# A change to a kernel

A Trainium2 kernel in raw Bass. Each change is traced through the code before it is run; then its result is given, and at the end why.

## The inputs

From the reference program:

~~~python
D_MODEL = 1024
BATCH = 1
SEQ = 256
DEPTH = 2
D_RNN = D_MODEL
RG_HEADS = 4
RG_BLOCK = D_RNN // RG_HEADS
RG_CONV_WIDTH = 4
RG_C = 8.0
D_CONV = D_MODEL
CONV_KERNEL = 31
D_FF = D_MODEL * 7 // 2
N_EXPERTS = 8
TOP_K = 2
D_FF_EXPERT = D_MODEL * 7 // 2
RMS_EPS = 1e-6
LN_EPS = 1e-5
kernel_name = "hybrid_rglru_conformer_moe_trunk"
_drawn_inputs = setup_inputs
def setup_inputs(seed: int = 0) -> dict:
    key = jax.random.key(seed)
    ks = jax.random.split(key, 32)
    f32 = jnp.float32
    n_even = (DEPTH + 1) // 2
    n_odd = DEPTH // 2
    def nrm(k, shape, fan_in):
        return jax.random.normal(k, shape, f32) * (fan_in ** -0.5)
    def small(k, shape, scale=0.02):
        return jax.random.normal(k, shape, f32) * scale
    u = jax.random.uniform(ks[11], (n_even, D_RNN), f32, minval=0.9, maxval=0.999)
    rec_lambda = jnp.log(u) - jnp.log1p(-u)
    return {
        "x": jax.random.normal(ks[0], (BATCH, SEQ, D_MODEL), f32),
        "norm_mix": 1.0 + small(ks[1], (DEPTH, D_MODEL)),
        "norm_ffn": 1.0 + small(ks[2], (DEPTH, D_MODEL)),
        "norm_out": 1.0 + small(ks[3], (D_MODEL,)),
        "rec_w_in": nrm(ks[4], (n_even, D_MODEL, 2 * D_RNN), D_MODEL),
        "rec_conv_w": nrm(ks[5], (n_even, RG_CONV_WIDTH, D_RNN), RG_CONV_WIDTH),
        "rec_conv_b": small(ks[6], (n_even, D_RNN)),
        "rec_gate_a_w": nrm(ks[7], (n_even, RG_HEADS, RG_BLOCK, RG_BLOCK), RG_BLOCK),
        "rec_gate_a_b": small(ks[8], (n_even, RG_HEADS, RG_BLOCK)),
        "rec_gate_x_w": nrm(ks[9], (n_even, RG_HEADS, RG_BLOCK, RG_BLOCK), RG_BLOCK),
        "rec_gate_x_b": small(ks[10], (n_even, RG_HEADS, RG_BLOCK)),
        "rec_lambda": rec_lambda,
        "rec_w_out": nrm(ks[12], (n_even, D_RNN, D_MODEL), D_RNN),
        "ffn_w_gate_up": nrm(ks[13], (n_even, D_MODEL, 2 * D_FF), D_MODEL),
        "ffn_w_down": nrm(ks[14], (n_even, D_FF, D_MODEL), D_FF),
        "cnv_w_pw1": nrm(ks[15], (n_odd, D_MODEL, 2 * D_CONV), D_MODEL),
        "cnv_b_pw1": small(ks[16], (n_odd, 2 * D_CONV)),
        "cnv_dw_w": nrm(ks[17], (n_odd, CONV_KERNEL, D_CONV), CONV_KERNEL),
        "cnv_dw_b": small(ks[18], (n_odd, D_CONV)),
        "cnv_ln_g": 1.0 + small(ks[19], (n_odd, D_CONV)),
        "cnv_ln_b": small(ks[20], (n_odd, D_CONV)),
        "cnv_w_pw2": nrm(ks[21], (n_odd, D_CONV, D_MODEL), D_CONV),
        "cnv_b_pw2": small(ks[22], (n_odd, D_MODEL)),
        "moe_router": nrm(ks[23], (n_odd, D_MODEL, N_EXPERTS), D_MODEL),
        "moe_w_gate_up": nrm(ks[24], (n_odd, N_EXPERTS, D_MODEL, 2 * D_FF_EXPERT), D_MODEL),
        "moe_w_down": nrm(ks[25], (n_odd, N_EXPERTS, D_FF_EXPERT, D_MODEL), D_FF_EXPERT),
    }
def setup_inputs(seed=0):
    import zlib
    import numpy as np
    out = dict(_drawn_inputs(seed))
    spreads = {}
    factors = {'norm_out': 27.07,
     'rec_gate_a_b': 8.0,
     'rec_gate_x_b': 8.0,
     'cnv_ln_b': 2.967,
     'cnv_b_pw1': 3.46,
     'cnv_dw_b': 2.718,
     'cnv_ln_g': 2.818}
    for name, (base, spread) in spreads.items():
        noise = np.random.default_rng([zlib.crc32(name.encode()), seed]).standard_normal(out[name].shape)
        drawn = base * np.exp(spread * noise) if base else spread * noise
        out[name] = __import__('jax').numpy.asarray(drawn.astype(out[name].dtype))
    for name, factor in factors.items():
        out[name] = (out[name] * factor).astype(out[name].dtype)
    return out
~~~

## The kernel

This version passes the check below. Parts that the changes do not touch are left out, as marked.

~~~python
import concourse.bass as bass
from concourse import mybir
from contextlib import ExitStack
F32 = mybir.dt.float32
F32R = mybir.dt.float32r
I32 = mybir.dt.int32
ACT = mybir.ActivationFunctionType
ALU = mybir.AluOpType
AX = mybir.AxisListType
P = 128
D = 1024
SEQ = 256
TT = SEQ // P
KT = D // P
FF = D * 7 // 2
NC = 512
NB = FF // NC
HEADS = 4
NE = 8
REC_TAPS = 4
DW_TAPS = 31
RMS_EPS = 1e-6
LN_EPS = 1e-5
RAW = 6
PARTS = 3
UNIT = 2048
BLOCK_UNITS = 6
EXPERT_UNITS = NB * BLOCK_UNITS
V_MIX, V_FFN, V_CW, V_CB, V_GA, V_GX, V_LAM = 0, 2, 4, 8, 9, 10, 11
V_PW, V_DW, V_DWB, V_LNG, V_LNB = 12, 14, 45, 46, 47
NV = 48
U_IN = 0
U_GATES = 6
U_Y1 = 8
U_OUT = 10
U_FFN = 14
U_PW1 = U_FFN + EXPERT_UNITS
U_PW2 = U_PW1 + 8
U_MOE = U_PW2 + 4
N_UNITS = U_MOE + NE * EXPERT_UNITS
TURN_BANKS = ((0, 1, 2, 3), (0, 2, 1, 3), (4, 6, 5, 7))
LAST_BANKS = (6, 0)
PE_TAPS = 14
def build(nc, A, out):
    ctx = ExitStack()
    with ctx:
        def sem(name):
            return ctx.enter_context(nc.semaphore(name))
        def sb(name, shape, dt=F32, stack=ctx):
            return stack.enter_context(nc.sbuf_tensor(name, shape, dt))
# ... lines 51 to 54 left out
        ident = sb("ident", [P, P])
# ... lines 56 to 61 left out
        xt_hi = sb("xt_hi", [P, KT, SEQ], F32R)
# ... lines 63 to 79 left out
            sil = sb("sil", [P, TT, NC], F32, s)
# ... lines 81 to 125 left out
        ps = ctx.enter_context(nc.psum_tensor("ps", [P, 8, NC], F32))
        unit_landed = [sem(f"unit_landed{i}") for i in range(RAW)]
        hi_ready, lo_ready, units_used = sem("hi_ready"), sem("lo_ready"), sem("units_used")
# ... lines 129 to 159 left out
        m_sil, m_hid, m_t, m_hthi, m_htlo = (sem(n) for n in (
            "m_sil", "m_hid", "m_t", "m_hthi", "m_htlo"))
# ... lines 162 to 165 left out
        def tile4(ap):
            return ap.rearrange("(k p) n -> p k n", p=P)
        def slot4(t, s):
            return t[:, s, :].rearrange("p (k n) -> p k n", k=4)
        def half(mat, kh, col):
            return tile4(mat[kh * NC:(kh + 1) * NC, col:col + NC])
# ... lines 172 to 187 left out
            def load(base, src, rounds=0):
                slot_n = base % RAW
                if base >= RAW:
                    sp_.wait_ge(lo_ready, base - (RAW - 1) + RAW * rounds)
                dst = raw[:, slot_n, :].rearrange("p (k n) -> p k n", k=src.shape[1])
                sp_.dma_start(dst, src).then_inc(unit_landed[slot_n], 16)
            for n, src in enumerate(rec_units):
                load(n, src)
            def ffn_gate_up(side, kh, j):
                return tile4(ffn_gu[kh * NC:(kh + 1) * NC, bass.ds(side * FF + NC * j, NC)])
            def ffn_down(j, c):
                return tile4(ffn_dn[bass.ds(NC * j, NC), c * NC:(c + 1) * NC])
# ... lines 200 to 208 left out
            def gate_up(e, j, k):
                col = (k // 2) * FF
                return moe_gu[bass.ds(e, 1), (k % 2) * NC:(k % 2 + 1) * NC, bass.ds(col + NC * j, NC)].rearrange(
                    "e (k p) n -> p (e k) n", p=P)
            def down(s, c):
                return tile4(moe_dn[bass.ds(s * NC, NC), c * NC:(c + 1) * NC])
            def expert_step(e, j, first):
                s = NB * e + j
                for k in range(BLOCK_UNITS):
                    load(first - 2 + k, gate_up(e, j, k) if k < 4 else down(s - 1, k - 4), s)
            def expert_weights(first):
                for k in range(4):
                    load(first + k, gate_up(0, 0, k))
                with sp_.Fori(1, NB) as j:
                    expert_step(0, j, first)
                with sp_.Fori(1, NE) as e:
                    with sp_.Fori(0, NB) as j:
                        expert_step(e, j, first)
                for c in range(2):
                    load(first + NE * EXPERT_UNITS - 2 + c, down(NE * NB - 1, c))
# ... lines 229 to 239 left out
        def _(pool):
            nc.gpsimd.memset(ident[:], 0.0).then_inc(pool_step, 1)
            pool.wait_ge(pool_step, 1)
            nc.gpsimd.affine_select(out=ident[:], in_=ident[:], compare_op=ALU.not_equal, fill=1.0, base=0,
# ... lines 244 to 246 left out
            def root_of_var(n):
                pool.wait_ge(var_ready, n + 1)
                nc.gpsimd.tensor_tensor(rstd[:], var[:], mhalf[:], ALU.pow).then_inc(rstd_ready, 1)
# ... lines 250 to 266 left out
            nc.gpsimd.iota(iota[:], [[1, 2 * P]], base=0, channel_multiplier=0,
                           allow_small_or_imprecise_dtypes=True).then_inc(consts, 1)
            pool.wait_ge(pool_step, 3)
            nc.gpsimd.affine_select(out=earlier[:], in_=earlier[:], compare_op=ALU.is_ge, fill=0.0, base=-1,
# ... lines 271 to 275 left out
        def _(act):
# ... lines 277 to 279 left out
            def link(ins):
                steps[0] += 1
                ins.then_inc(act_step, 1)
                act.wait_ge(act_step, steps[0])
            def split_hi(base, rounds=0):
                slot_n, part = base % RAW, base % PARTS
                act.wait_ge(unit_landed[slot_n], 16 * (base // RAW + 1) + 16 * rounds)
                if base >= PARTS:
                    act.wait_ge(units_used, base - (PARTS - 1) + RAW * rounds)
                nc.scalar.activation(w_hi[:, part, :], raw[:, slot_n, :], ACT.Copy).then_inc(hi_ready, 1)
            def half_squares(c, keep):
                for t in range(TT):
                    s = slice(c * NC, (c + 1) * NC)
                    nc.scalar.activation(keep[:, t, s], res[:, t, s], ACT.Square, scale=D ** -0.5,
                                         accum_out=ss[:, c, t:t + 1]).then_inc(squares, 1)
            def norm_square(n, keep):
                for c in range(2):
                    if n:
                        act.wait_ge(res_ready, 2 * (n - 1) + c + 1)
                    elif c == 0:
                        act.wait_ge(x_landed, 32)
                    half_squares(c, keep)
            def norm_hi(n, vrow):
                act.wait_ge(colv_ready, 1)
                for k in range(KT):
                    act.wait_ge(norm_t, 4 * n + k // 2 + 1)
                    nc.scalar.activation(xt_hi[:, k, :], ps[:, TURN_BANKS[n][k // 2], (k % 2) * SEQ:(k % 2 + 1) * SEQ], ACT.Copy,
                                         scale=colv[:, k, vrow:vrow + 1]).then_inc(xt_hi_ready, 1)
# ... lines 308 to 314 left out
            def x_evac(g):
                act.wait_ge(units_used, 2 * g + 2)
                b = 4 - 4 * g
                nc.scalar.activation(xpad[:, 4 * g:4 * g + 4, REC_TAPS - 1:], ps[:, b:b + 4, 0:SEQ], ACT.Copy).then_inc(x_out, 1)
            def xc_round(g):
                act.wait_ge(conv_done, g + 1)
                nc.scalar.activation(xc_hi[:, 4 * g:4 * g + 4, :], xc[:, 4 * g:4 * g + 4, :], ACT.Copy).then_inc(xc_hi_r, 1)
            def y_evac(g, used):
                act.wait_ge(units_used, used)
                b = 4 - 4 * g
                nc.scalar.activation(yb[:, 4 * g:4 * g + 4, :], ps[:, b:b + 4, 0:SEQ], ACT.Gelu_apprx_tanh).then_inc(y_out, 1)
            def gate_evac(g, dst, bank, vrow, ready):
                for k in range(4 * g, 4 * g + 4):
                    nc.scalar.activation(dst[:, k, :], ps[:, bank + k // 2, (k % 2) * SEQ:(k % 2 + 1) * SEQ], ACT.Sigmoid,
                                         bias=colv[:, k, vrow:vrow + 1]).then_inc(ready, 1)
# ... lines 330 to 369 left out
            def silu_gates(j, gate_done):
                act.wait_ge(units_used, gate_done)
                for t in range(TT):
                    nc.scalar.activation(sil[:, t, :], ps[:, 2 * t, :], ACT.Silu, scale=rstd[:, t:t + 1]).then_inc(f_sil, 1)
            def round_hidden(j):
                for t in range(TT):
                    act.wait_ge(f_t, TT * j + t + 1)
                    nc.scalar.activation(ht_hi[:, t, :, :], ps[:, 2 * t + 1, :].rearrange("p (q n) -> p q n", q=4),
                                         ACT.Copy).then_inc(f_hthi, 1)
# ... lines 379 to 445 left out
            def expert_pass(p, first):
                n0, s0 = p * NE, p * NE * NB
                y0, a0 = p * (NE + 1), p * TT * (NE + 1)
                def tokens_in(n, between=None):
                    if not isinstance(n, int) or n > 0:
                        act.wait_ge(units_used, RAW * (NB * n - 1) + first + 2)
                    for h in range(2):
                        if h and between is not None:
                            split_hi(between)
                        act.wait_ge(gathered, 2 * n + h + 1 + 2 * p * (NE + 1))
                        nc.scalar.activation(xe_hi[:, 4 * h:4 * h + 4, :].rearrange("p k n -> p (k n)"),
                                             ps[:, 6 + h, :], ACT.Copy).then_inc(xe_hi_r, 1)
                def silu(s, gate_done):
                    act.wait_ge(units_used, gate_done)
                    if not isinstance(s, int):
                        act.wait_ge(m_hid, s0 + s)
                    nc.scalar.activation(sil[:, 0, :], ps[:, 0, :], ACT.Silu).then_inc(m_sil, 1)
                def round_hidden(s):
                    act.wait_ge(m_t, s0 + 1 + s)
                    nc.scalar.activation(ht_hi[:, 0, :, :].rearrange("p q n -> p (q n)"), ps[:, 2, :],
                                         ACT.Copy).then_inc(m_hthi, 1)
                def round_output(e, used):
                    act.wait_ge(units_used, used)
                    nc.scalar.activation(ye_hi[:, :], ps[:, 4:6, :].rearrange("p b n -> p (b n)"), ACT.Copy).then_inc(ye_hi_r, 1)
                def keep_place(e, scattered_before):
                    if scattered_before is not None:
                        act.wait_ge(scattered, scattered_before)
                    act.wait_ge(pick_t, e + 1 + p * (NE + 1))
                    nc.scalar.activation(place_e[:, :, :].rearrange("p t n -> p (t n)"), ps[:, 3, 0:TT * P],
                                         ACT.Copy).then_inc(place_r, 1)
                def step(e, j, output_of_last=False):
                    s = NB * e + j
                    for k in (0, 1):
                        split_hi(first - 2 + k, s)
                    if output_of_last:
                        round_output(e - 1, first - 2 + RAW * s)
                    for k in (2, 3):
                        split_hi(first - 2 + k, s)
                    silu(s, first + RAW * s)
                    round_hidden(s - 1)
                    for k in (4, 5):
                        split_hi(first - 2 + k, s)
                split_hi(first), split_hi(first + 1)
                tokens_in(0, between=first + 2)
                split_hi(first + 3)
                silu(0, first + 2)
                with act.Fori(1, 2) as j:
                    step(0, j)
                keep_place(0, None)
                with act.Fori(2, NB) as j:
                    step(0, j)
                tokens_in(1)
                with act.Fori(1, NE) as e:
                    step(e, 0)
                    step(e, 1, output_of_last=True)
                    keep_place(e, a0 + TT * e)
                    with act.Fori(2, NB) as j:
                        step(e, j)
                    tokens_in(e + 1)
                last = first + NE * EXPERT_UNITS - 2
# ... lines 506 to 513 left out
            crowd = act.value_load(most[0:1, 0:1], min_val=0, max_val=SEQ)
            with act.If(crowd > P):
                expert_pass(1, N_UNITS)
            act.wait_ge(moe_over, 1)
# ... lines 518 to 521 left out
        def _(dve):
            steps = [0]
            def link(ins):
                steps[0] += 1
                ins.then_inc(dve_step, 1)
                dve.wait_ge(dve_step, steps[0])
            def split_lo(base, rounds=0):
                slot_n, part = base % RAW, base % PARTS
                dve.wait_ge(hi_ready, base + 1 + RAW * rounds)
                nc.vector.tensor_tensor(w_lo[:, part, :], raw[:, slot_n, :], w_hi[:, part, :].bitcast(F32),
                                        ALU.subtract).then_inc(lo_ready, 1)
            def mean_square(n):
                dve.wait_ge(squares, 2 * TT * (n + 1))
                nc.vector.scalar_tensor_tensor(out=var[:], in0=ss[:, 0, :], scalar=RMS_EPS, in1=ss[:, 1, :],
                                               op0=ALU.add, op1=ALU.add).then_inc(var_ready, 1)
            def norm_scale(n, keep):
                mean_square(n)
                dve.wait_ge(rstd_ready, n + 1)
                for c in range(2):
                    s = slice(c * NC, (c + 1) * NC)
                    for t in range(TT):
                        ins = nc.vector.tensor_scalar(keep[:, t, s], res[:, t, s], rstd[:, t:t + 1], None, ALU.mult)
                    ins.then_inc(normed_ready, 1)
            def norm_lo(n, vrow):
                for k in range(KT):
                    dve.wait_ge(xt_hi_ready, KT * n + (k | 1) + 1)
                    nc.vector.scalar_tensor_tensor(
                        out=xt_lo[:, k, :], in0=ps[:, TURN_BANKS[n][k // 2], (k % 2) * SEQ:(k % 2 + 1) * SEQ],
                        scalar=colv[:, k, vrow:vrow + 1], in1=xt_hi[:, k, :].bitcast(F32),
                        op0=ALU.mult, op1=ALU.subtract).then_inc(xt_lo_ready, 1)
# ... lines 552 to 578 left out
            def xc_rest(g):
                dve.wait_ge(xc_hi_r, g + 1)
                s = slice(4 * g, 4 * g + 4)
                nc.vector.tensor_tensor(xc_lo[:, s, :], xc[:, s, :], xc_hi[:, s, :].bitcast(F32), ALU.subtract).then_inc(xc_lo_r, 1)
# ... lines 583 to 623 left out
            split_lo(13), split_lo(14), split_lo(15)
            def add_residual(used, bank):
                for c in range(2):
                    dve.wait_ge(units_used, used - 1 + c)
                    for t in range(TT):
                        s = slice(c * NC, (c + 1) * NC)
                        ins = nc.vector.tensor_tensor(res[:, t, s], res[:, t, s], ps[:, bank + 2 * t + c, :], ALU.add)
                    ins.then_inc(res_ready, 1)
# ... lines 632 to 639 left out
            def hidden_block(j, up_done):
                dve.wait_ge(units_used, up_done)
                for t in range(TT):
                    dve.wait_ge(f_sil, TT * j + t + 1)
                    nc.vector.scalar_tensor_tensor(out=hid[:, t, :], in0=ps[:, 2 * t + 1, :], scalar=rstd[:, t:t + 1],
                                                   in1=sil[:, t, :], op0=ALU.mult, op1=ALU.mult).then_inc(f_hid, 1)
            def rest_hidden(j):
                for t in range(TT):
                    dve.wait_ge(f_hthi, TT * j + t + 1)
                    nc.vector.tensor_tensor(ht_lo[:, t, :, :].rearrange("p q n -> p (q n)"), ps[:, 2 * t + 1, :],
                                            ht_hi[:, t, :, :].bitcast(F32).rearrange("p q n -> p (q n)"),
                                            ALU.subtract).then_inc(f_htlo, 1)
# ... lines 652 to 671 left out
            def glu(g):
                dve.wait_ge(units_used, U_PW1 + 4 * g + 4)
                for i in range(4):
                    k = 4 * g + i
                    dve.wait_ge(c_sig, k + 1)
                    nc.vector.scalar_tensor_tensor(
                        out=upad[:, k, DW_TAPS - 1:], in0=ps[:, 4 + i, 0:SEQ],
                        scalar=colv[:, k, V_PW:V_PW + 1], in1=sig[:, i, :], op0=ALU.add, op1=ALU.mult).then_inc(c_u, 1)
            def taps(g, count):
                for tap in count:
                    for k in range(4 * g, 4 * g + 4):
                        src = upad[:, k, tap:tap + SEQ]
                        w = colv[:, k, V_DW + tap:V_DW + tap + 1]
                        if tap == DW_TAPS - 1:
                            ins = nc.vector.tensor_scalar(dw[:, k, :], src, w, colv[:, k, V_DWB:V_DWB + 1], ALU.mult, ALU.add)
                        else:
                            ins = nc.vector.scalar_tensor_tensor(out=dw[:, k, :], in0=src, scalar=w, in1=dw[:, k, :],
                                                                 op0=ALU.mult, op1=ALU.add)
                    link(ins)
            def join_taps(g):
                for k in range(4 * g, 4 * g + 4):
                    dve.wait_ge(diag_used, (k + 1) * PE_TAPS)
                    nc.vector.tensor_tensor(dw[:, k, :], dw[:, k, :], ps[:, k % 4, 0:SEQ], ALU.add).then_inc(dw_done, 1)
# ... lines 695 to 747 left out
            def rest_tokens(t):
                dve.wait_ge(xs_hi_r, t + 1)
                nc.vector.tensor_tensor(xs_lo[:, t, :], normed_f[:, t, :], xs_hi[:, t, :].bitcast(F32), ALU.subtract).then_inc(xs_lo_r, 1)
# ... lines 751 to 780 left out
            def softmax():
                dve.wait_ge(exp_l, 1)
                dve.wait_ge(ranked, 1)
                link(nc.vector.tensor_tensor(gate[:, :, :], gate[:, :, :], chosen[:, :, :], ALU.mult))
                link(nc.vector.tensor_reduce(small[:, 2:2 + TT], gate[:, :, :], AX.X, ALU.add))
                link(nc.vector.reciprocal(small[:, 4:4 + TT], small[:, 2:2 + TT]))
                link(nc.vector.tensor_tensor(gate[:, :, :], gate[:, :, :],
                                             small[:, 4:4 + TT].unsqueeze(2).broadcast_to([P, TT, NE]), ALU.mult))
                link(nc.vector.tensor_reduce(small[:, 6:7], ps[:, 2, 0:NE], AX.X, ALU.max))
                nc.vector.tensor_copy(most[:, :], small[:, 6:7]).then_inc(most_r, 1)
            def expert_pass(p, first):
                n0, s0 = p * NE, p * NE * NB
                y0, a0 = p * (NE + 1), p * TT * (NE + 1)
                def make_pick(n):
                    if not isinstance(n, int):
                        dve.wait_ge(pick_t, n + p * (NE + 1))
                    for t in range(TT):
                        ins = nc.vector.tensor_scalar(pick[:, t, :], iota[:, p * P:(p + 1) * P],
                                                      slot[:, t, bass.ds(n, 1)], None, ALU.is_equal)
                    ins.then_inc(pick_r, 1)
                def tokens_in(n, between=None):
                    for h in range(2):
                        if h and between is not None:
                            split_lo(between)
                        dve.wait_ge(xe_hi_r, 2 * n + h + 1 + 2 * p * (NE + 1))
                        nc.vector.tensor_tensor(xe_lo[:, 4 * h:4 * h + 4, :].rearrange("p k n -> p (k n)"), ps[:, 6 + h, :],
                                                xe_hi[:, 4 * h:4 * h + 4, :].bitcast(F32).rearrange("p k n -> p (k n)"),
                                                ALU.subtract).then_inc(xe_lo_r, 1)
                def hidden(s, up_done):
                    dve.wait_ge(m_sil, s0 + 1 + s)
                    dve.wait_ge(units_used, up_done)
                    nc.vector.tensor_tensor(hid[:, 0, :], sil[:, 0, :], ps[:, 1, :], ALU.mult).then_inc(m_hid, 1)
                def rest_hidden(s):
                    dve.wait_ge(m_hthi, s0 + 1 + s)
                    nc.vector.tensor_tensor(ht_lo[:, 0, :, :].rearrange("p q n -> p (q n)"), ps[:, 2, :],
                                            ht_hi[:, 0, :, :].bitcast(F32).rearrange("p q n -> p (q n)"),
                                            ALU.subtract).then_inc(m_htlo, 1)
                def rest_output(e):
                    dve.wait_ge(ye_hi_r, y0 + 1 + e)
                    nc.vector.tensor_tensor(ye_lo[:, :], ps[:, 4:6, :].rearrange("p b n -> p (b n)"), ye_hi[:, :].bitcast(F32),
                                            ALU.subtract).then_inc(ye_lo_r, 1)
                def add_output(e, t):
                    dve.wait_ge(scattered, a0 + TT * e + t + 1)
                    nc.vector.scalar_tensor_tensor(
                        out=res[:, t, :], in0=ps[:, 6:8, :].rearrange("p b n -> p (b n)"),
                        scalar=gate[:, t, bass.ds(e, 1)], in1=res[:, t, :], op0=ALU.mult, op1=ALU.add).then_inc(added, 1)
                def step(e, j, output_of_last=False):
                    s = NB * e + j
                    for k in (0, 1):
                        split_lo(first - 2 + k, s)
                    if output_of_last:
                        rest_output(e - 1)
                    split_lo(first, s)
                    if output_of_last:
                        add_output(e - 1, 0)
                    split_lo(first + 1, s)
                    rest_hidden(s - 1)
                    for k in (4, 5):
                        split_lo(first - 2 + k, s)
                    hidden(s, first + 2 + RAW * s)
                    if output_of_last:
                        add_output(e - 1, 1)
                make_pick(0)
                if p == 0:
                    softmax()
                split_lo(first)
                tokens_in(0, between=first + 1)
                split_lo(first + 2), split_lo(first + 3)
                hidden(0, first + 4)
                with dve.Fori(1, 2) as j:
                    step(0, j)
                with dve.Fori(1, 2) as n:
                    make_pick(n)
                with dve.Fori(2, NB) as j:
                    step(0, j)
                tokens_in(1)
                with dve.Fori(1, NE) as e:
                    step(e, 0)
                    step(e, 1, output_of_last=True)
                    make_pick(e + 1)
                    with dve.Fori(2, NB) as j:
                        step(e, j)
                    tokens_in(e + 1)
                last = first + NE * EXPERT_UNITS - 2
# ... lines 865 to 880 left out
            crowd = dve.value_load(most[0:1, 0:1], min_val=0, max_val=SEQ)
            with dve.If(crowd > P):
                expert_pass(1, N_UNITS)
            nc.vector.memset(small[:, 7:8], 0.0).then_inc(moe_over, 1)
# ... lines 885 to 891 left out
        def _(pe):
            def passes(dst, stat, mov, start, stop, loose=False):
                (sh, sl), (mh, ml) = stat, mov
                nc.tensor.matmul(dst, sh, ml, start=start, stop=False, skip_group_check=loose)
                nc.tensor.matmul(dst, sl, mh, start=False, stop=False, skip_group_check=loose)
                return nc.tensor.matmul(dst, sh, mh, start=False, stop=stop, skip_group_check=loose)
            def turn_tokens(src, ready, count, banks, done):
                for k in range(KT):
                    if k % 4 == 0:
                        pe.wait_ge(ready, count + k // 4 + 1)
                    for t in range(TT):
                        c = (k % 2) * SEQ + t * P
                        ins = nc.tensor.transpose(ps[:, banks[k // 2], c:c + P], src[:, t, k * P:(k + 1) * P], ident[:])
                    if k % 2:
                        ins.then_inc(done, 1)
            def channel_major(u0, banks, xt, fresh=None):
                for kh in range(2):
                    if fresh is not None:
                        pe.wait_ge(xt_lo_ready, fresh + 4 * (kh + 1))
                    u = u0 + kh
                    pe.wait_ge(lo_ready, u + 1)
                    q = u % PARTS
                    for nt in range(4):
                        for k in range(4):
                            c = slice(k * NC + nt * P, k * NC + nt * P + P)
                            ins = passes(ps[:, banks + nt, 0:SEQ], (w_hi[:, q, c], w_lo[:, q, c]),
                                         (xt[0][:, 4 * kh + k, :], xt[1][:, 4 * kh + k, :]),
                                         start=(kh == 0 and k == 0), stop=(kh == 1 and k == 3))
                    ins.then_inc(units_used, 1)
            def token_major(u0, zt, bank, ready):
                for kh in range(2):
                    pe.wait_ge(ready, kh + 1)
                    for c in range(2):
                        u = u0 + 2 * kh + c
                        pe.wait_ge(lo_ready, u + 1)
                        q = u % PARTS
                        for t in range(TT):
                            for k in range(4):
                                s = slice(t * P, (t + 1) * P)
                                ins = passes(ps[:, bank + 2 * t + c, :], (zt[0][:, 4 * kh + k, s], zt[1][:, 4 * kh + k, s]),
                                             (w_hi[:, q, k * NC:(k + 1) * NC], w_lo[:, q, k * NC:(k + 1) * NC]),
                                             start=(kh == 0 and k == 0), stop=(kh == 1 and k == 3))
                        ins.then_inc(units_used, 1)
            pe.wait_ge(consts, 1)
            pe.wait_ge(vecs_landed, 16)
            for k in range(KT):
                ins = nc.tensor.transpose(ps[:, 7, k * NV:(k + 1) * NV], vec_rows[:, k * P:(k + 1) * P], ident[0:NV, 0:NV])
            ins.then_inc(vec_t, 1)
            turn_tokens(normed, normed_ready, 0, TURN_BANKS[0], norm_t)
            xt = (xt_hi, xt_lo)
            pe.wait_ge(colv_ready, 1)
            channel_major(0, 4, xt, fresh=0)
            channel_major(2, 0, xt)
            pe.wait_ge(x_out, 1)
            channel_major(4, 4, xt)
            pe.wait_ge(x_out, 2)
            pe.wait_ge(xc_lo_r, 2)
            for gate_n in range(2):
# ... lines 950 to 956 left out
                        for k in range(2):
                            c = slice((2 * h + k) * 2 * P + jt * P, (2 * h + k) * 2 * P + jt * P + P)
                            ins = passes(ps[:, 4 * gate_n + h, jt * SEQ:(jt + 1) * SEQ],
                                         (w_hi[:, q, c], w_lo[:, q, c]),
                                         (xc_hi[:, 2 * h + k, :], xc_lo[:, 2 * h + k, :]), start=(k == 0), stop=(k == 1))
                ins.then_inc(units_used, 1)
            pe.wait_ge(r_out, KT)
            channel_major(U_Y1, 0, xt)
            pe.wait_ge(i_out, KT)
            token_major(U_OUT, (xc_hi, xc_lo), 4, z_lo_r)
            pe.wait_ge(y_out, 2)
            turn_tokens(res, res_ready, 0, TURN_BANKS[1], norm_t)
            def hidden_transpose(dst, src):
                for q in range(4):
                    ins = nc.tensor.transpose(dst[:, q * P:(q + 1) * P], src[:, q * P:(q + 1) * P], ident[:])
                return ins
            def project(dst, xt_k, q, k, start, stop, loose):
                return passes(dst, xt_k, (w_hi[:, q, k * NC:(k + 1) * NC], w_lo[:, q, k * NC:(k + 1) * NC]), start, stop, loose)
            def ffn_project(side, base, rounds=0, fresh=False):
                for kh in range(2):
                    if fresh:
                        pe.wait_ge(xt_lo_ready, KT + 4 * (kh + 1))
                    pe.wait_ge(lo_ready, base + kh + 1 + RAW * rounds)
                    for t in range(TT):
                        s = slice(t * P, (t + 1) * P)
                        for k in range(4):
                            kk = 4 * kh + k
                            ins = project(ps[:, 2 * t + side, :], (xt_hi[:, kk, s], xt_lo[:, kk, s]), (base + kh) % PARTS, k,
                                          start=(kk == 0), stop=(kk == KT - 1), loose=False)
                    ins.then_inc(units_used, 1)
                    if side == 0 and kh == 0 and not fresh:
                        ffn_turn(rounds - 1)
            def ffn_turn(j):
                for t in range(TT):
                    pe.wait_ge(f_hid, TT * j + t + 1)
                    hidden_transpose(ps[:, 2 * t + 1, :], hid[:, t, :]).then_inc(f_t, 1)
            def ffn_down(j, base, rounds=0, first=False):
                for c in range(2):
                    pe.wait_ge(lo_ready, base + c + 1 + RAW * rounds)
                    for t in range(TT):
                        if c == 0:
                            pe.wait_ge(f_htlo, TT * j + t + 1)
                        for k in range(4):
                            ins = project(ps[:, 4 + 2 * t + c, :], (ht_hi[:, t, k, :], ht_lo[:, t, k, :]), (base + c) % PARTS, k,
                                          start=(first and k == 0), stop=False, loose=True)
                    ins.then_inc(units_used, 1)
            def ffn_step(j, first=False):
                pe.wait_ge(f_sil, TT * j)
                ffn_project(0, U_FFN - 2, j)
                ffn_down(j - 1, U_FFN, j, first)
                ffn_project(1, U_FFN + 2, j)
            ffn_project(0, U_FFN, fresh=True)
            ffn_project(1, U_FFN + 2)
            ffn_step(1, first=True)
            with pe.Fori(2, NB) as j:
                ffn_step(j)
            ffn_turn(NB - 1)
            ffn_down(NB - 1, U_PW1 - 2)
            turn_tokens(normed_c, normed_ready, 2, TURN_BANKS[2], norm_t)
            for g in range(2):
                if g:
                    pe.wait_ge(c_sig, 4)
                channel_major(U_PW1 + 4 * g, 0, xt, fresh=None if g else 2 * KT)
                if g:
                    pe.wait_ge(c_u, 4)
                channel_major(U_PW1 + 4 * g + 2, 4, xt)
            pe.wait_ge(consts, 5)
            pe.wait_ge(c_sig, KT)
            for k in range(KT):
                pe.wait_ge(c_u, k + 1)
                if k >= 4:
                    pe.wait_ge(dw_done, k - 3)
                for i in range(PE_TAPS):
                    n = k * PE_TAPS + i
                    pe.wait_ge(diag_ready, n + 1)
                    nc.tensor.matmul(ps[:, k % 4, 0:SEQ], diag[:, n % 4, :], upad[:, k, i:i + SEQ],
                                     start=(i == 0), stop=(i == PE_TAPS - 1)).then_inc(diag_used, 1)
            for k in range(KT):
                pe.wait_ge(dw_done, k + 1)
                ins = nc.tensor.matmul(ps[:, 4, 0:SEQ], mean_w[:], dw[:, k, :], start=(k == 0), stop=(k == KT - 1))
            ins.then_inc(mean_t, 1)
            pe.wait_ge(sq_sum_ready, 2)
            for t in range(TT):
                for g in range(2):
                    ins = nc.tensor.matmul(ps[:, 5, t:t + 1], sq_sum[:, g, t * P:(t + 1) * P], mean_w[:, 0:1],
                                           start=(g == 0), stop=(g == 1))
            ins.then_inc(var_t, 1)
            pe.wait_ge(spread_r, 1)
            for t in range(TT):
                ins = nc.tensor.matmul(ps[:, 6, t * P:(t + 1) * P], mean_w[:], spread[:, t, :], start=True, stop=True)
            ins.then_inc(lnb_t, 1)
            token_major(U_PW2, (z_hi, z_lo), 0, cz_lo)
            turn_tokens(res, res_ready, 4, range(4, 8), xr_t)
            pe.wait_ge(router_ready, 1)
            for k in range(KT):
                pe.wait_ge(xr_out, k // 2 + 1)
                ins = nc.tensor.matmul(ps[0:NE, 0, 0:SEQ], router[:, k, :], routed_t[:, k // 2, (k % 2) * SEQ:(k % 2 + 1) * SEQ],
                                       start=(k == 0), stop=(k == KT - 1))
            ins.then_inc(logits_t, 1)
            pe.wait_ge(logit_rows_r, 1)
            for t in range(TT):
                ins = nc.tensor.transpose(ps[:, 1, t * NE:(t + 1) * NE], logit_rows[:, t * P:(t + 1) * P], ident[0:NE, 0:NE])
            ins.then_inc(logits_t, 1)
            pe.wait_ge(ranked, 1)
            nc.tensor.matmul(ps[:, 6, 0:NE], upper[:], chosen[:, 0, :], start=True, stop=True)
            nc.tensor.matmul(ps[:, 6, NE:2 * NE], ones[:], chosen[:, 0, :], start=True, stop=False)
            nc.tensor.matmul(ps[:, 6, NE:2 * NE], upper[:], chosen[:, 1, :], start=False, stop=True)
            nc.tensor.matmul(ps[:, 2, 0:NE], ones[:], chosen[:, 0, :], start=True, stop=False)
            nc.tensor.matmul(ps[:, 2, 0:NE], ones[:], chosen[:, 1, :], start=False, stop=True).then_inc(counted, 1)
            def expert_pass(p, first):
                n0, s0 = p * NE, p * NE * NB
                y0, a0 = p * (NE + 1), p * TT * (NE + 1)
                def weights(base, rounds=0):
                    pe.wait_ge(lo_ready, base + 1 + RAW * rounds)
                    return base % PARTS
                def gate_or_up(bank, base, rounds=0, tokens=None):
                    for kh in range(2):
                        if tokens is not None:
                            pe.wait_ge(xe_lo_r, tokens + kh)
                        q = weights(base + kh, rounds)
                        for k in range(4):
                            kk = 4 * kh + k
                            ins = project(ps[:, bank, :], (xe_hi[:, kk, :], xe_lo[:, kk, :]), q, k,
                                          start=(kk == 0), stop=(kk == KT - 1), loose=False)
                        ins.then_inc(units_used, 1)
                def turn(s):
                    pe.wait_ge(m_hid, s0 + 1 + s)
                    hidden_transpose(ps[:, 2, :], hid[:, 0, :]).then_inc(m_t, 1)
                def down(s, base, rounds=0):
                    pe.wait_ge(m_htlo, s0 + 1 + s)
                    for c in range(2):
                        q = weights(base + c, rounds)
                        for k in range(4):
                            ins = project(ps[:, 4 + c, :], (ht_hi[:, 0, k, :], ht_lo[:, 0, k, :]), q, k,
                                          start=False, stop=False, loose=True)
                        ins.then_inc(units_used, 1)
                def gather(n):
                    pe.wait_ge(pick_r, n + 1 + p * (NE + 1))
                    for k in range(KT):
                        dst = ps[:, 6 + k // 4, (k % 4) * P:(k % 4 + 1) * P]
                        for t in range(TT):
                            for part, x in enumerate((xs_hi, xs_lo)):
                                ins = nc.tensor.matmul(dst, x[:, t, k * P:(k + 1) * P], pick[:, t, :],
                                                       start=(t == 0 and part == 0), stop=(t == TT - 1 and part == 1))
                        if k % 4 == 3:
                            ins.then_inc(gathered, 1)
                    for t in range(TT):
                        ins = nc.tensor.transpose(ps[:, 3, t * P:(t + 1) * P], pick[:, t, :].bitcast(F32), ident[:])
                    ins.then_inc(pick_t, 1)
                def scatter_half(t, c, bank):
                    for part, y in enumerate((ye_hi, ye_lo)):
                        ins = nc.tensor.matmul(ps[:, bank + c, :], place_e[:, t, :], y[:, c * NC:(c + 1) * NC],
                                               start=(part == 0), stop=(part == 1))
                    return ins
                def scatter(t):
                    scatter_half(t, 0, 6)
                    scatter_half(t, 1, 6).then_inc(scattered, 1)
                def open_output():
                    for c in range(2):
                        nc.tensor.matmul(ps[:, 4 + c, :], zeros[:, 0:P], zeros[:, :], start=True, stop=False,
                                         skip_group_check=True)
                def step(e, j, scatter_last=False):
                    s = NB * e + j
                    pe.wait_ge(m_sil, s0 + s)
                    gate_or_up(0, first - 2, s)
                    if scatter_last:
                        pe.wait_ge(place_r, n0 + e)
                        pe.wait_ge(ye_lo_r, y0 + e)
                        scatter(0)
                    turn(s - 1)
                    gate_or_up(1, first, s)
                    if scatter_last:
                        pe.wait_ge(added, a0 + TT * e - 1)
                        scatter(1)
                        open_output()
                    down(s - 1, first + 2, s)
                gather(0)
                open_output()
                gate_or_up(0, first, tokens=1 + 2 * p * (NE + 1))
                gate_or_up(1, first + 2)
                with pe.Fori(1, 2) as j:
                    step(0, j)
                pe.wait_ge(place_r, n0 + 1)
                gather(1)
                with pe.Fori(2, NB) as j:
                    step(0, j)
                with pe.Fori(1, NE) as e:
                    pe.wait_ge(xe_lo_r, 2 * e + 2 + 2 * p * (NE + 1))
                    step(e, 0)
                    step(e, 1, scatter_last=True)
                    pe.wait_ge(place_r, n0 + e + 1)
                    pe.wait_ge(added, a0 + TT * e)
                    gather(e + 1)
                    with pe.Fori(2, NB) as j:
                        step(e, j)
                last = first + NE * EXPERT_UNITS - 2
                turn(NE * NB - 1)
# ... lines 1154 to 1164 left out
            crowd = pe.value_load(most[0:1, 0:1], min_val=0, max_val=SEQ)
            with pe.If(crowd > P):
                expert_pass(1, N_UNITS)
            pe.nop()
    return nc
_VECTORS = ["norm_mix", "norm_ffn", "rec_conv_w", "rec_conv_b", "rec_gate_a_b", "rec_gate_x_b", "rec_lambda",
            "cnv_b_pw1", "cnv_dw_w", "cnv_dw_b", "cnv_ln_g", "cnv_ln_b"]
_INS = ["x", "norm_ffn", "norm_out", "rec_w_in", "rec_gate_a_w", "rec_gate_x_w", "rec_w_out", "ffn_w_gate_up",
        "ffn_w_down", "cnv_w_pw1", "cnv_w_pw2", "cnv_b_pw2", "moe_router", "moe_w_gate_up", "moe_w_down"]
def kernel(**inputs):
# ... lines 1175 to 1181 left out
    for name, a in laid.items():
        a = np.ascontiguousarray(a)
        arrays[f"in_{name}"] = a
        aps[name] = nc.dram_tensor(f"in_{name}", a.shape, F32, kind="ExternalInput").ap()
    out = nc.dram_tensor("out", (1, SEQ, D), F32, kind="ExternalOutput").ap()
# ... lines 1187 to 1190 left out
~~~

## The check

Each version is built for the chip and then run in the instruction-level simulator with its race detector on. The run must end, and the outputs must be finite and agree with the reference within bounds. A version can fail by a data race, a semaphore race, a deadlock, NaN or inf, wrong values, a read of memory that it has not written, or a refusal by the build. The simulator fills memory that was never written with NaN and refuses most reads of bytes that still belong to an earlier tile. The race detector takes semaphore waits and drains, with what follows from them, as order. Queue order serves between TensorE's matmuls and transposes, except in the row-tile case below; on another engine it does not order a compute instruction's write after an earlier compute instruction's read, whatever the distance. It also counts as data races, when nothing orders them, two engines on one PSUM bank and 32-partition quadrant, reads included; two matmuls from different row tiles of one tiling mode into one bank and quadrant; and two Pool instructions in which different Q7 cores both read or both write the same 16 partitions, the cores being counted from each operand's start partition. A wait on an engine's compute instruction covers its earlier compute instructions. Most reads of SBUF or PSUM bytes last written under another tensor's name are refused, padding included.

## Change 1, to the kernel above

~~~diff
--- before.py
+++ after.py
@@ -473,9 +473,9 @@
                     act.wait_ge(pick_t, e + 1 + p * (NE + 1))
                     nc.scalar.activation(place_e[:, :, :].rearrange("p t n -> p (t n)"), ps[:, 3, 0:TT * P],
                                          ACT.Copy).then_inc(place_r, 1)
-                def step(e, j, output_of_last=False):
+                def step(e, j, output_of_last=False, skip=0):
                     s = NB * e + j
-                    for k in (0, 1):
+                    for k in range(skip, 2):
                         split_hi(first - 2 + k, s)
                     if output_of_last:
                         round_output(e - 1, first - 2 + RAW * s)
@@ -487,10 +487,11 @@
                         split_hi(first - 2 + k, s)
                 split_hi(first), split_hi(first + 1)
                 tokens_in(0, between=first + 2)
-                split_hi(first + 3)
+                split_hi(first + 3), split_hi(first + 4)
                 silu(0, first + 2)
+                split_hi(first + 5)
                 with act.Fori(1, 2) as j:
-                    step(0, j)
+                    step(0, j, skip=2)
                 keep_place(0, None)
                 with act.Fori(2, NB) as j:
                     step(0, j)
@@ -824,9 +825,9 @@
                     nc.vector.scalar_tensor_tensor(
                         out=res[:, t, :], in0=ps[:, 6:8, :].rearrange("p b n -> p (b n)"),
                         scalar=gate[:, t, bass.ds(e, 1)], in1=res[:, t, :], op0=ALU.mult, op1=ALU.add).then_inc(added, 1)
-                def step(e, j, output_of_last=False):
+                def step(e, j, output_of_last=False, skip=0):
                     s = NB * e + j
-                    for k in (0, 1):
+                    for k in range(skip, 2):
                         split_lo(first - 2 + k, s)
                     if output_of_last:
                         rest_output(e - 1)
@@ -845,10 +846,11 @@
                     softmax()
                 split_lo(first)
                 tokens_in(0, between=first + 1)
-                split_lo(first + 2), split_lo(first + 3)
+                for k in range(2, 6):
+                    split_lo(first + k)
                 hidden(0, first + 4)
                 with dve.Fori(1, 2) as j:
-                    step(0, j)
+                    step(0, j, skip=2)
                 with dve.Fori(1, 2) as n:
                     make_pick(n)
                 with dve.Fori(2, NB) as j:
@@ -932,11 +934,17 @@
                                              (w_hi[:, q, k * NC:(k + 1) * NC], w_lo[:, q, k * NC:(k + 1) * NC]),
                                              start=(kh == 0 and k == 0), stop=(kh == 1 and k == 3))
                         ins.then_inc(units_used, 1)
+            def keep_clock(count, bank):
+                for _ in range(count):
+                    nc.tensor.matmul(ps[:, bank, :], xt_hi[:, 0, 0:P], xt_hi[:, 0:2, :].rearrange("p k n -> p (k n)"),
+                                     start=True, stop=True)
             pe.wait_ge(consts, 1)
             pe.wait_ge(vecs_landed, 16)
             for k in range(KT):
                 ins = nc.tensor.transpose(ps[:, 7, k * NV:(k + 1) * NV], vec_rows[:, k * P:(k + 1) * P], ident[0:NV, 0:NV])
             ins.then_inc(vec_t, 1)
+            for _ in range(10):
+                nc.tensor.matmul(ps[:, 6, 0:P], ident[:], ident[:], start=True, stop=True)
             turn_tokens(normed, normed_ready, 0, TURN_BANKS[0], norm_t)
             xt = (xt_hi, xt_lo)
             pe.wait_ge(colv_ready, 1)
@@ -963,6 +971,7 @@
             pe.wait_ge(r_out, KT)
             channel_major(U_Y1, 0, xt)
             pe.wait_ge(i_out, KT)
+            keep_clock(28, 7)
             token_major(U_OUT, (xc_hi, xc_lo), 4, z_lo_r)
             pe.wait_ge(y_out, 2)
             turn_tokens(res, res_ready, 0, TURN_BANKS[1], norm_t)
@@ -1012,6 +1021,7 @@
                 ffn_step(j)
             ffn_turn(NB - 1)
             ffn_down(NB - 1, U_PW1 - 2)
+            keep_clock(16, 0)
             turn_tokens(normed_c, normed_ready, 2, TURN_BANKS[2], norm_t)
             for g in range(2):
                 if g:
@@ -1032,19 +1042,24 @@
                     nc.tensor.matmul(ps[:, k % 4, 0:SEQ], diag[:, n % 4, :], upad[:, k, i:i + SEQ],
                                      start=(i == 0), stop=(i == PE_TAPS - 1)).then_inc(diag_used, 1)
             for k in range(KT):
+                if k == 4:
+                    keep_clock(12, 7)
                 pe.wait_ge(dw_done, k + 1)
                 ins = nc.tensor.matmul(ps[:, 4, 0:SEQ], mean_w[:], dw[:, k, :], start=(k == 0), stop=(k == KT - 1))
             ins.then_inc(mean_t, 1)
+            keep_clock(18, 7)
             pe.wait_ge(sq_sum_ready, 2)
             for t in range(TT):
                 for g in range(2):
                     ins = nc.tensor.matmul(ps[:, 5, t:t + 1], sq_sum[:, g, t * P:(t + 1) * P], mean_w[:, 0:1],
                                            start=(g == 0), stop=(g == 1))
             ins.then_inc(var_t, 1)
+            keep_clock(6, 7)
             pe.wait_ge(spread_r, 1)
             for t in range(TT):
                 ins = nc.tensor.matmul(ps[:, 6, t * P:(t + 1) * P], mean_w[:], spread[:, t, :], start=True, stop=True)
             ins.then_inc(lnb_t, 1)
+            keep_clock(20, 7)
             token_major(U_PW2, (z_hi, z_lo), 0, cz_lo)
             turn_tokens(res, res_ready, 4, range(4, 8), xr_t)
             pe.wait_ge(router_ready, 1)
@@ -1057,12 +1072,14 @@
             for t in range(TT):
                 ins = nc.tensor.transpose(ps[:, 1, t * NE:(t + 1) * NE], logit_rows[:, t * P:(t + 1) * P], ident[0:NE, 0:NE])
             ins.then_inc(logits_t, 1)
+            keep_clock(12, 3)
             pe.wait_ge(ranked, 1)
             nc.tensor.matmul(ps[:, 6, 0:NE], upper[:], chosen[:, 0, :], start=True, stop=True)
             nc.tensor.matmul(ps[:, 6, NE:2 * NE], ones[:], chosen[:, 0, :], start=True, stop=False)
             nc.tensor.matmul(ps[:, 6, NE:2 * NE], upper[:], chosen[:, 1, :], start=False, stop=True)
             nc.tensor.matmul(ps[:, 2, 0:NE], ones[:], chosen[:, 0, :], start=True, stop=False)
             nc.tensor.matmul(ps[:, 2, 0:NE], ones[:], chosen[:, 1, :], start=False, stop=True).then_inc(counted, 1)
+            keep_clock(9, 3)
             def expert_pass(p, first):
                 n0, s0 = p * NE, p * NE * NB
                 y0, a0 = p * (NE + 1), p * TT * (NE + 1)
~~~

### Trace

1. Hunks in order.
 - ACT `step` gains `skip`, so k runs over `range(skip, 2)`.
 - The ACT prologue adds `split_hi(first + 4)` before `silu(0, ...)` and `split_hi(first + 5)` after it, and the first `step(0, j)` uses skip=2. It touches raw, w_hi, hi_ready.
 - DVE `step` gains `skip`. Its prologue splits first+2 to first+5 before `hidden(0, first + 4)`. It touches w_lo, lo_ready.
 - PE gains `keep_clock`, which reads xt_hi and writes all 512 columns of one bank.
 - Ten ident matmuls go to bank 6 columns 0:128.
 - keep_clock goes to bank 7 (28), bank 0 (16), bank 7 (12, 18, 6, 20) and bank 3 (12, 9).

2. Do the unrolled splits name the same units as the removed ones? The removed call is `split_hi(first - 2 + k, s)` with s=1, since `Fori(1, 2)` gives j=1. Its landed wait is 16*((first-2)//6+1)+16. The new one is 16*((first+4)//6+1), and first+4 = (first-2)+6, so the two are equal. Slot %6 and part %3 are unchanged. The units_used wait was (first-2)-2+6 = first+2; the new one is (first+4)-2 = first+2. For k=1 both give first+3. On DVE the hi_ready wait was (first-2)+1+6 = first+5, and is now first+4+1. No unit is skipped or doubled: trip j=1 drops k=0,1, and later trips have skip=0. The same arithmetic serves p=1 with first = N_UNITS.

3. Can w_hi or w_lo be overwritten early? Unit first+4 shares a part with first+1; units_used ≥ first+2 means that unit first+1 was multiplied, which itself needed lo_ready first+2. Unit first+5 shares with first+2 and waits for first+3. The DVE write of w_lo follows hi_ready for the same unit, so it inherits that order. Raw slots: SP loads first+4 after lo_ready first-1, by the unchanged `load`. Both buffers are ordered.

4. Deadlock question in the new prologue.
 - ACT: split first+3 needs used first+1; split first+4 needs used first+2; silu(0) needs used first+2; split first+5 needs used first+3.
 - PE: `gate_or_up(0, first, ...)` needs lo_ready first+1 and first+2 and both xe_lo_r counts. DVE supplies these through split_lo(first), half 0, split_lo(first+1), half 1. Half 1 needs ACT's second xe_hi, which stands before split first+3.
 - PE then runs `gate_or_up(1, first + 2)`, needing lo_ready first+3 and first+4. DVE reaches these in its k=2,3 splits, fed by ACT splits first+2 and first+3. So used first+3 arrives without waiting for hidden(0).
 - DVE's split_lo(first+5) needs hi_ready first+6, issued after silu(0), whose wait is already met. Then hidden(0) needs m_sil 1 and used first+4.
 - PE step 1: m_sil ≥ 1, then units first+4 and first+5, both already split. turn(0) needs m_hid 1, which DVE gives after its fourth split.
 - ACT in step 1: splits first+6 and first+7 need used first+4 and first+5; silu(1) needs m_hid 1 and used first+6. round_hidden(0) then needs m_t 1.
 No cycle appears. The steps for j=2 up to 6 and for later experts start from the same counts as before.

5. Do the moved splits upset banks 0, 1 or 2? PE rewrites bank 0 only after `pe.wait_ge(m_sil, s0 + s)`. It rewrites bank 1 after turn(s-1), which waits for m_hid. These waits are not moved.

6. Ten ident matmuls, bank 6. ident is complete by `pe.wait_ge(consts, 1)`. The column vectors sit in bank 7 (8*48 = 384 columns), and whoever evacuates them reads bank 7 only. Bank 6 is first used afterwards by PE itself: TURN_BANKS[0] is 0 to 3, then channel_major(0, 4) writes 4 to 7 with start. fp32 operands, 128 columns: legal.

7. keep_clock operands. The stationary is 128 columns of F32R; the moving operand is two adjacent 256-column rows merged to 512. The output is 512 fp32, one whole bank, as the Trainium skill's PSUM page demands. Every call has start and stop set, so the `first_mm` clearing of a bank's bits matters only if a live group lies there.

8. keep_clock(28, 7). Who still reads bank 7? Gate 1 lies in banks 4 to 7, read by `gate_evac` with `bank + k // 2`; `pe.wait_ge(i_out, KT)` precedes the filler. y_evac(0) also reads banks 4 to 7, before gate 1 could write them; that wait is among the missing gate lines and is not new. y_evac(1) has b=0 and reads 0 to 3. Previously bank 7 was written only after z_lo_r, but no printed reader falls in the gap. token_major then starts bank 7 afresh on PE. xt_hi was acquired through xt_lo_ready in channel_major.

9. keep_clock(16, 0). The last reader of bank 0 is `silu_gates(6)`, incrementing f_sil to 13. DVE's hidden_block waits for f_sil, and `ffn_turn(NB - 1)` waits for f_hid 13 and 14, so PE has it transitively. The open loose groups of ffn_down lie in banks 4 to 7, so their bits survive the start flag; add_residual reads those, not 0. xt_hi is next written by norm_hi(2), after norm_t ≥ 9, which PE raises on transposes behind the filler.

10. keep_clock on bank 7 in the conv section. glu(1) reads bank 4+3 = 7 for k=7. The tap loop waits c_u up to 8 before the mean loop begins. join_taps reads `k % 4`, banks 0 to 3. The mean group is open in bank 4 at k=4 while the filler clears only bank 7. Variance goes to 5 and the `spread` product to 6, so their readers need not touch 7.

11. Could some later tensor share xt_hi's bytes while filler reads them? xt_hi is created with the default `stack=ctx`, so its space lives to the end. Whether z_hi or another name is a view of it lies in declarations left out; nothing printed says so.

12. keep_clock(12, 3) and (9, 3). The U_PW2 output covers banks 0 to 3. The turn of res waits for res_ready 5 and 6, the latter raised after add_residual read bank 3. Logits use 0 and 1, counts 6 and 2, softmax reads 2. Bank 3's next use is the pick transposes in gather(0), by PE, read only after pick_t. The 8-row logit transposes go to bank 1, so no row-tile clash arises.

13. Weighing: the reordered splits keep units and thresholds, and each filler bank was drained by a wait before it. The riskiest access is keep_clock(28, 7), placed ahead of z_lo_r; `pe.wait_ge(i_out, KT)` closes it. What remains is an unseen alias of xt_hi or an unseen bank reader, either of which could be a data race. A pass is forecast.

Verdict before the run: it passes the check (chance of passing: 86 in 100).

### Result

The version failed with a data race.

~~~text
RaceCondition: Single-core race (core 0)
WRITE(sil) without proper synchronization with prior op READ(sil) which is DVE instruction #438, but this WRITE is only synchronized with DVE instructions through #437.
Prior Instruction I-2368 : DVE TensorTensor wait:S[units_used]>=72 out=[dt.float32@hid_set:[[1024, 128], [1, 512]]] in=[dt.float32@sil_set:[[1024, 128], [1, 512]], dt.float32@ps_set+512:[[4096, 128], [1, 512]]] op=AluOpType.mult  update:S[m_hid]++1
Current Instruction I-1140 : ACT Activation wait:S[units_used]>=74 out=[dt.float32@sil_set:[[1024, 128], [1, 512]]] in=[dt.float32@ps_set:[[4096, 128], [1, 512]], 0, 1, 0] func=ActivationFunctionType.Silu  update:S[m_sil]++1
~~~

## Trying a fix

The message sets ACT's write of `sil` against DVE #438, the read in `hidden(0, first + 4)`: with first = 68 its wait is 72. The writer's 74 is `first + RAW * s` at s = 1, so it is `silu(1)`. No `m_hid` wait shows on it; likely `Fori(1, 2)` yields a plain int, so `if not isinstance(s, int)` skips that wait. Before the change, `hidden(0)` preceded `split_lo(first + 4)`, so a `units_used` count that includes unit first+4 covered it through `lo_ready`. The new `for k in range(2, 6):` places both splits ahead of `hidden(0)`. Count 74 now proves only `split_lo(first + 5)`, #437, and `turn(0)` comes later on PE. Step 4's `m_hid 1` was never waited for. The repair must supply that wait and keep the early splits. `make_pick(1)` has the same test, but `rest_hidden(0)` already places it behind `gather(0)`.

~~~diff
--- before.py
+++ after.py
@@ -458,5 +458,5 @@
                 def silu(s, gate_done):
                     act.wait_ge(units_used, gate_done)
-                    if not isinstance(s, int):
+                    if not isinstance(s, int) or s > 0:
                         act.wait_ge(m_hid, s0 + s)
                     nc.scalar.activation(sil[:, 0, :], ps[:, 0, :], ACT.Silu).then_inc(m_sil, 1)
~~~

At s = 1 the wait is for `s0 + 1`, which `hidden(0)` raises in either pass, so the read precedes the write. The new risk is a deadlock: `hidden(0)` needs `silu(0)`, ACT's `split_hi(first + 5)` and PE's count first+4, all reachable before `silu(1)`. `silu(0)` still skips the wait, and register steps already have it. The fillers precede the reported point, so a second fault would most likely lie in later expert steps, whose order is unchanged. Chance of passing: 90 in 100.

The patched version passed the check.

The pass confirms that the added test `or s > 0` puts the missing wait into the build: no other line differs from the failing version. The patched version was not run on a chip. It cures the fault and keeps the early splits and the fillers. The only overlap it gives up is the unsafe one of `silu(1)` with `hidden(0)`, since `sil[:, 0, :]` is a single buffer. The run reports no other fault; whether it took the second pass, behind `crowd > P`, is not shown.

## Why change 1 failed

The check's rule decides the case: a wait on an engine's compute instruction covers its earlier compute instructions, and none of its later ones. Without the direct wait nothing orders the rewrite after the read, so the failing version could corrupt `sil` on a chip. It was not run on one.

The trace in hindsight. Step 4 wrote "silu(1) needs m_hid 1" and took that wait as emitted, although it stands behind `if not isinstance(s, int):` and its argument comes from the one-trip `act.Fori(1, 2)`. Step 2 rightly noted that the loop gives j=1, but no step asked whether that value is a plain Python int, which the patched run shows it to be: otherwise `or s > 0` would have changed nothing. Step 5 asked what the moved splits do to "banks 0, 1 or 2" and left out `sil`, the buffer read by the very instruction the splits were moved across. Step 3 followed only w_hi, w_lo and raw.

In later trips `split_lo(first - 1, s)` still follows `hidden(s - 1)`, so their order never rested on `m_hid` and gave no proof that the wait is there. Step 13 ranked a filler as the riskiest access, but the report names none of them, and the patched version passes with every filler in place. Its list of what remained, an unseen alias of `xt_hi` or an unseen bank reader, was incomplete too, since the race on `sil` lies in printed lines.

To carry over. When a signalling instruction is moved ahead of a read or a write on the same engine, list every buffer whose next conflicting access was ordered only because that later signal covered the earlier one. Where a direct wait must take over, check that it is emitted, especially behind a Python type test on a loop variable.
